# A change to a kernel

A Trainium2 kernel in raw Bass. Each change is traced through the code before it is run; then its result is given, and at the end why.

## The inputs

From the reference program:

~~~python
D_MODEL = 1024
BATCH = 1
SEQ = 1024
DEPTH = 2
DEC_BATCH = 8
DEC_SEQ = 16
PAST_LEN = 1024
CHUNK = 64
N_EVEN = (DEPTH + 1) // 2
N_ODD = DEPTH // 2
EPS = 1e-6
CONV_W = 4
NEG_INF = -1e30
LRU_WIDTH = D_MODEL // 2
LRU_HEADS = 8
LRU_BLOCK = LRU_WIDTH // LRU_HEADS
LRU_C = 8.0
HEAD_DIM = 64
ATT_HEADS = (D_MODEL // 2) // HEAD_DIM
ATT_KV_HEADS = 2
ATT_GROUP = ATT_HEADS // ATT_KV_HEADS
WINDOW = 128
ROT_DIM = HEAD_DIM // 4
ROPE_THETA = 500000.0
ATT_WIDTH = ATT_HEADS * HEAD_DIM
KV_WIDTH = ATT_KV_HEADS * HEAD_DIM
EVEN_IN = 2 * LRU_WIDTH + ATT_WIDTH + 2 * KV_WIDTH + ATT_WIDTH
EVEN_MIX = LRU_WIDTH + ATT_WIDTH
EVEN_SPLITS = (LRU_WIDTH, 2 * LRU_WIDTH, 2 * LRU_WIDTH + ATT_WIDTH,
               2 * LRU_WIDTH + ATT_WIDTH + KV_WIDTH, 2 * LRU_WIDTH + ATT_WIDTH + 2 * KV_WIDTH)
GDN_DK = 128
GDN_DV = 128
GDN_HEADS = D_MODEL // GDN_DV
GDN_KW = GDN_HEADS * GDN_DK
GDN_VW = GDN_HEADS * GDN_DV
GDN_CONV_CH = 2 * GDN_KW + GDN_VW
~~~

The reference program's inputs, by name, type and shape:

~~~text
x_prompt: float32 [1, 1024, 1024]
x_sample: float32 [8, 16, 1024]
state_lru_conv: float32 [1, 8, 3, 512]
state_lru_h: float32 [1, 8, 512]
cache_swa_k: float32 [1, 8, 128, 2, 64]
cache_swa_v: float32 [1, 8, 128, 2, 64]
state_gdn_conv: float32 [1, 8, 3, 3072]
state_gdn_s: float32 [1, 8, 8, 128, 128]
c_prompt: float32 [1, 1024]
c_sample: float32 [8, 1024]
ev_mod_w: float32 [1, 1024, 3072]
ev_mod_b: float32 [1, 3072]
ev_norm_pre: float32 [1, 1024]
ev_norm_post: float32 [1, 1024]
ev_w_in: float32 [1, 1024, 2304]
lru_conv_w: float32 [1, 4, 512]
lru_conv_b: float32 [1, 512]
lru_w_a: float32 [1, 8, 64, 64]
lru_b_a: float32 [1, 512]
lru_w_x: float32 [1, 8, 64, 64]
lru_b_x: float32 [1, 512]
lru_lambda: float32 [1, 512]
swa_sinks: float32 [1, 8]
ev_w_out: float32 [1, 1024, 1024]
od_mod_w: float32 [1, 1024, 3072]
od_mod_b: float32 [1, 3072]
od_norm_pre: float32 [1, 1024]
od_norm_post: float32 [1, 1024]
od_w_in: float32 [1, 1024, 4112]
gdn_conv_w: float32 [1, 4, 3072]
gdn_a_log: float32 [1, 8]
gdn_dt_bias: float32 [1, 8]
gdn_head_norm: float32 [1, 128]
od_w_out: float32 [1, 1024, 1024]
~~~

## The kernel

This version passes the check below. Parts that the changes do not touch are left out, as marked.

~~~python
from contextlib import ExitStack
import numpy as np
import concourse.bass as bass
from concourse import mybir
F32 = mybir.dt.float32
ALU = mybir.AluOpType
ACT = mybir.ActivationFunctionType
AX = mybir.AxisListType
P = 128
D = 1024
KT = D // P
SEQ, NS, DS = 1024, 8, 16
NT = SEQ // P + 1
TOK = NT * P
# ... lines 15 to 17 left out
H = 8
HD = 64
TAPS = 4
PRE = TAPS - 1
# ... lines 22 to 24 left out
EPS = 1e-6
# ... lines 26 to 28 left out
def wait(eng, sem, value):
    eng.wait_ge(sem, value)
    if not isinstance(value, int):
        eng.sem_inc(PASSED[eng.engine], 1)
PASSED = {}
BA_GROUPS = 4
GROUPS, GB = 12, 9
# ... lines 36 to 43 left out
SLOTS = ([3, 3, 2, 3, 2, 3, 2, 3] + [3, 3] + [3, 3]
         + [2, 2] + [2, 2, 2] * 2 + [2, 2, 3] * 3 + [2, 2, 2] + [2, 2, 4]
         + [4, 4, 4])
TAIL = len(SLOTS) - 4
# ... lines 48 to 52 left out
def products(p):
    for i in range(*SPANS[p]):
        if i < UPPER:
            yield 0, GROUPS * 8 - UPPER + i
        else:
# ... lines 58 to 63 stand in the diff
class Count:
    def __init__(self, eng, sem):
        self.eng, self.sem, self.n, self.base = eng, sem, 0, 0
        self.last = sem, 0
    def mark(self, ins):
        self.n += 1
        self.last = self.sem, self.base + self.n
        return ins.then_inc(self.sem, 1)
    def tell(self, ins, sem, value):
        self.last = sem, value
        return ins.then_inc(sem, 1)
    def sync(self):
        wait(self.eng, *self.last)
# ... lines 77 to 88 left out
def nine(eng, count, body):
    c0 = count.n if count else 0
    body(0, 0, 0)
    per = count.n - c0 if count else 0
    body(1, 1, 0)
    body(2, 0, 1)
    with eng.Fori(1, 3) as i:
        if count:
            count.base = (i - 1) * (2 * per)
        body(i * 2 + 1, 1, i)
        body(i * 2 + 2, 0, i + 1)
    if count:
        count.base = 0
        count.n = c0 + 7 * per
    body(7, 1, 3)
    body(8, 0, 4)
def past(t, n):
    return not isinstance(t, int) or t >= n
# ... lines 107 to 111 left out
def encoder(nc, I, O):
    ctx = ExitStack()
    with ctx:
        sem_made = {}
        def sem(name):
            if name not in sem_made:
                sem_made[name] = ctx.enter_context(nc.semaphore(name))
            return sem_made[name]
        ARENA = 53200
        mem = ctx.enter_context(nc.sbuf_tensor("mem", [P, ARENA], F32))
        psum = ctx.enter_context(nc.psum_tensor("psum", [P, 8, 512], F32))
        at = [0]
        def take(*shape):
            n = int(np.prod(shape))
            ap = mem[:, at[0]:at[0] + n]
            at[0] += n
            assert at[0] <= ARENA, at[0]
            if len(shape) > 1:
                names = "abcd"[:len(shape)]
                ap = ap.rearrange(f"p ({' '.join(names)}) -> p {' '.join(names)}",
                                  **{k: s for k, s in zip(names[1:], shape[1:])})
            return ap
        HT = take(KT, TOK)
        YT = take(KT, TOK)
        ident = take(P)
        gate = take(2, D)
# ... lines 138 to 140 left out
        stat = take(16)
        halfneg = take(8)
        fixed_end = at[0]
        X = take(NT, D)
        x_end = at[0]
        def tok(ap, t):
            return ap[:, :, bass.ds(t * P, P)]
        wout_at = at[0]
        wout = take(KT, D)
        yst, xh = take(2, KT, P), take(2, D)
        oj, otmp = take(D), take(D)
# ... lines 152 to 157 left out
        at[0] = wout_at
# ... lines 159 to 176 left out
        at[0] = ring_at
# ... lines 178 to 190 left out
        mx, m2, nm, es, den, d2, rd = (take(8) for _ in range(7))
        att_end = at[0]
# ... lines 193 to 199 stand in the diff
        IDc, LMc = take(32), take(5, 32)
        RR, VN, QE, SP = take(P), take(P), take(P), take(P)
        RR8, VN8, QE8 = take(P), take(P), take(P)
        SQJ, halfpos = take(P), take(NT)
        assert at[0] <= wout_at
        at[0] = wout_at
        wr = take(4, KT, P)
        s1_at = at[0]
        S1 = take(3, TOK)
# ... lines 209 to 214 stand in the diff
        VM = take(2, P)
        KQS = take(2, P)
# ... lines 217 to 219 left out
        hc_at = at[0]
# ... lines 221 to 225 left out
        CB1 = take(3 * H, 1 + NS, PRE)
        assert at[0] <= ARENA
        OO = VB
        at[0] = s1_at
        Z, Z1, Z2, GR = take(2, TOK), take(2, TOK), take(2, TOK), take(3, TOK)
        wba = take(KT, 40)
# ... lines 232 to 245 stand in the diff
        block = ctx.enter_context(nc.Block())
        B = lambda b: psum[:, b, :]
        @block.sync
        def _(sp):
            PASSED[sp.engine] = sem("sp_passed")
            for ap, name in ((ident, "ident"), (cT, "cT"), (npre, "npre")):
                sp.dma_start(ap, I[name]).then_inc(sem("const_in"), 16)
            def mod_rows(l):
# ... lines 254 to 259 left out
                for g in range(4):
                    sp.dma_start(sel[32 * g:32 * g + 9], I["sel"]).then_inc(sem("modb_in"), 16)
                sp.dma_start(npost, I["npost"][l:l + 1, :].broadcast_to([P, D])
                             ).then_inc(sem("modb_in"), 16)
            def mod_loads(l, n):
                if n >= 2:
                    sp.wait_ge(sem("mod_mm"), 6 * l + n - 1)
                sp.dma_start(mw[l][:, n % 2], I["modw"][l, n]).then_inc(sem(f"mw_in{n % 2}"), 16)
            for q, (a, b) in enumerate(X_PIECES):
                sp.dma_start(X[:, a:b], I["x"][:, a:b]).then_inc(sem(f"x_in{q}"), 16)
# ... lines 270 to 323 left out
            sp.dma_start(wout[:, 0:wo_d], I["wout"][0, :, 0:wo_d]).then_inc(sem("wout_in"), 16)
# ... lines 325 to 327 left out
            sp.wait_ge(sem("out0"), 64)
            sp.wait_ge(sem("kout"), 32)
            sp.dma_start(wout[:, wo_d:], I["wout"][0, :, wo_d:]).then_inc(sem("wout_in"), 16)
# ... lines 331 to 333 left out
            sp.wait_ge(sem("x1_done"), NT)
# ... lines 335 to 350 left out
            for q in range(4):
                r = slice(32 * q, 32 * q + 32)
                sp.dma_start(LMc[r], I["lmask"][0:32, 0:5, 0:32]).then_inc(sem("l1_in"), 16)
                sp.dma_start(IDc[r], I["ident"][0:32, 0:32]).then_inc(sem("l1_in"), 16)
# ... lines 355 to 373 left out
            for i in range(3):
                sp.wait_ge(sem("pj_mm"), 3 * i + 3)
                weights(1, ORDER[i])
            def head(h, ahead):
                if not (isinstance(h, int) and h == 0):
# ... lines 379 to 384 stand in the diff
                    sp.wait_ge(sem("pj_mm"), 12 * h + 12)
                    weights(h + 1, 3)
                    sp.wait_ge(sem("eq_ready"), 3 * h + 3)
                    rows(h + 1)
                for i in range(3):
                    if ahead > 1:
                        sp.wait_ge(sem("pj_mm"), 12 * h + 3 * i + 15)
                        weights(h + 2, ORDER[i])
                    if i == 1:
                        sp.wait_ge(sem("sample_dve"), 6 * h + SAMPLE_DVE["state"])
                        sp.dma_start(O["ss"][bass.ds(h, 1)].rearrange("a p s v -> p (a s) v"), SS1
                                     ).then_inc(sem("ss_out"), 16)
                sp.wait_ge(sem("st_ready"), 8 * h + 8)
                sp.dma_start(O["sp"][bass.ds(h, 1)].rearrange("a p v -> p (a v)"), SP
# ... lines 399 to 426 stand in the diff
            sp.wait_ge(sem("ss_out"), 16 * H)
            sp.wait_ge(sem("out1"), 16)
        @block.gpsimd
        def _(pool):
            c = Count(pool, sem("pool_own"))
            PASSED[pool.engine] = sem("pool_passed")
            c.mark(pool.memset(halfneg, -0.5))
            c.sync()
            def norm(l, t, slot):
                T = l * NT + t
                st = lambda q: stat[:, 3 * slot + q:3 * slot + q + 1]
                wait(pool, sem("n_ss"), T + 1)
                c.mark(pool.tensor_scalar(st(1), st(0), 1.0 / D, EPS, ALU.mult, ALU.add))
                c.sync()
                pool.tensor_tensor(st(2), st(1), halfneg[:, 0:1], ALU.pow).then_inc(sem("n_rs"), 1)
# ... lines 442 to 454 left out
            def stage(t):
                if not (isinstance(t, int) and t == 0):
                    wait(pool, sem("qkv_mm"), t)
                pool.tensor_copy(hst, tok(HT, t)).then_inc(sem("hst_ready"), 1)
            def window(t):
# ... lines 460 to 463 left out
                pool.tensor_copy(kw, kT[:, bass.ds(t * P, 2 * P)]).then_inc(sem("kw_ready"), 1)
                if not (isinstance(t, int) and t == 0):
                    wait(pool, sem("pv_mm"), 4 * t)
                pool.tensor_copy(vw, V[:, bass.ds(t, 2)]).then_inc(sem("vw_ready"), 1)
# ... lines 468 to 470 left out
            wait(pool, sem("out0"), 32)
            c.mark(pool.memset(kT[:, 0:P], 0.0))
# ... lines 473 to 498 stand in the diff
            pool.memset(U1[:, :, 0:PRE], 0.0).then_inc(sem("u1_zero"), 1)
            def staged(h):
                wait(pool, sem("dve_step"), DVE_STEP["ca_ready"])
                c.tell(pool.tensor_copy(HCn, CA[:, :, :, bass.ds(h, 1)].rearrange("p q t a -> p q (t a)")),
                       sem("hcn_ready"), h + 1)
            def compact(h):
# ... lines 505 to 509 left out
                c.tell(i, sem("eec_ready"), h + 1)
                c.sync()
            def hist1(h, i):
# ... lines 513 to 515 left out
                pool.tensor_copy(CB1[:, bass.ds(h * 3 + m, 1), 0], U1[:, i:i + 1, SEQ:US]
                                 ).then_inc(sem("hist1"), 1)
# ... lines 518 to 520 left out
                ), sem("hist1"), 6 * h + 2 * i + 2)
# ... lines 522 to 571 left out
            def head(h, ahead=True):
                rest(h, ahead)
                scan(h, ahead)
                if ahead:
                    front(h + 1)
# ... lines 577 to 582 left out
            for i in range(3):
                hist1(0, i)
            compact(0)
            c.sync()
# ... lines 587 to 596 stand in the diff
            def mm(*a, **k):
                return pe.matmul(*a, **k)
            def tr(out, in_, n=P):
                return pe.transpose(out, in_, ident[0:n, 0:n])
            def mod_chunk(l, n, slot, turn, bank):
                pe.wait_ge(sem(f"mw_in{slot}"), 16 * (3 * l + 1) + 16 * turn)
# ... lines 603 to 664 left out
            def gates(m):
                first = isinstance(m, int) and m == 0
# ... lines 667 to 694 left out
            def att(t):
                first = isinstance(t, int) and t == 0
                sample = isinstance(t, int) and t == NT - 1
# ... lines 698 to 727 left out
                def turn(u):
# ... lines 729 to 753 left out
                for u in range(1, 4):
                    turn(u)
# ... lines 756 to 760 left out
            att(7)
# ... lines 762 to 779 stand in the diff
            pe.wait_ge(sem("out_ev"), NT)
# ... lines 781 to 793 left out
            def product(h, j):
# ... lines 795 to 797 left out
                if k == 0:
                    if n == 0:
                        pe.wait_ge(sem(f"w1_in{m}"), 16 * h + 16)
                    if g < 2:
                        if not (isinstance(h, int) and h == 0):
                            pe.wait_ge(sem("z_ev"), 3 * h + g - 1)
                    elif g < 11:
                        pe.wait_ge(sem("pj_ev"), 9 * h + g - 1)
                    else:
                        pe.wait_ge(sem("z_ev"), 3 * h + 1)
                x = mm(B(g % 2)[:, 0:NC], wr[:, m, k], HT[:, k, n * NC:(n + 1) * NC],
                       start=(k == 0), stop=(k == KT - 1))
                if k == KT - 1:
                    x.then_inc(sem("pj_mm"), 1)
# ... lines 812 to 814 left out
            def fill(h, p, ahead):
# ... lines 816 to 821 stand in the diff
                        a = col(m, k)[:, r]
                        x = mm(B(bank)[r, 32 * k:32 * k + 32], a, a, start=True, stop=True)
                return x
            def transposes(bank, m, ks, name, at=0):
                for i, k in enumerate(ks):
                    x = tr(at_(bank, at + i), col(m, k))
# ... lines 828 to 832 left out
            def gram_k(h):
                pe.wait_ge(sem("s1_ready"), 3 * h + 1)
                if not (isinstance(h, int) and h == 0):
                    pe.wait_ge(sem("sample_dve"), 6 * h)
                gram_tiles(5, 0).then_inc(sem("gc_mm"), 1)
            def gram_q(h):
                first = isinstance(h, int) and h == 0
                pe.wait_ge(sem("s1_ready"), 3 * h + 2)
# ... lines 841 to 847 stand in the diff
            def rest(h, ahead):
                first = isinstance(h, int) and h == 0
                lo, hi = range(4), range(4, 8)
                L = 6 * h
# ... lines 852 to 860 stand in the diff
                        pairs(4, 0, 1, (8,), "gq_mm", 2)
                    elif n == 2:
                        pairs(2, 0, 0, lo, "gram_mm")
                    elif n == 3:
# ... lines 865 to 879 left out
                for lv in range(1, 5):
                    n = NT if lv < 4 else NT - 1
                    wait(pe, sem("lv_ready"), 4 * h + lv)
                    if lv == 1:
                        wait(pe, sem("x0_ready"), h + 1)
                    else:
                        wait(pe, sem("n_ev1"), L + lv - 1)
# ... lines 887 to 938 left out
            def scan(h, ahead):
                for k in range(8):
# ... lines 941 to 946 left out
                            pe.wait_ge(sem("sample_dve"), 6 * h + SAMPLE_DVE["kqs"])
# ... lines 948 to 963 left out
                        pe.wait_ge(sem("sample_dve"), 6 * h + SAMPLE_DVE["r"])
                        mm(at_(4, 0), YF[:, 8], RR8, start=True, stop=True).then_inc(sem("sample_mm"), 1)
                    elif k == 3:
                        pe.wait_ge(sem("sample_dve"), 6 * h + SAMPLE_DVE["vn"])
# ... lines 968 to 971 left out
                    mm(at_(6, 2), KD[:, k], VN, start=True, stop=True).then_inc(sem("kv_mm"), 1)
# ... lines 973 to 976 left out
                    mm(at_(7, 1), EQ[:, k], VN, start=True, stop=True).then_inc(sem("o_mm"), 1)
                    if k == 4:
                        pe.wait_ge(sem("sample_dve"), 6 * h + SAMPLE_DVE["vm"])
                        pe.wait_ge(sem("sample_dve"), 6 * h + SAMPLE_DVE["o"])
# ... lines 981 to 984 left out
                    elif k == 6:
                        pe.wait_ge(sem("sample_dve"), 6 * h + SAMPLE_DVE["state"])
# ... lines 987 to 989 left out
            def outputs(h, n, ks, bank):
                pe.wait_ge(sem("on_ready"), 3 * h + n + 1)
                for i, k in enumerate(ks):
                    x = tr(at_(bank, i), OO[:, k])
                x.then_inc(sem("o_tp"), 1)
            def head(h, ahead=True):
                rest(h, ahead)
                scan(h, ahead)
# ... lines 998 to 1008 stand in the diff
            for q in range(3):
# ... lines 1010 to 1012 left out
            i.then_inc(sem("col_tr"), 1)
# ... lines 1014 to 1027 stand in the diff
            PASSED[act.engine] = sem("act_passed")
            wait(act, sem("const_in"), 48)
            act.activation(ctmp, cT, ACT.Tanh, scale=0.5).then_inc(sem("act_step"), 1)
            def square(l, t, slot):
                if l or past(t, 1):
                    wait(act, sem("n_ss"), l * NT + t)
                act.activation(oj, X[:, bass.ds(t, 1)].rearrange("p a d -> p (a d)"), ACT.Square,
                               accum_out=stat[:, 3 * slot:3 * slot + 1]).then_inc(sem("n_ss"), 1)
# ... lines 1036 to 1039 left out
            def scaled(l, t, slot):
# ... lines 1041 to 1043 left out
                act.activation(xh[:, slot], X[:, bass.ds(t, 1)].rearrange("p a d -> p (a d)"), ACT.Copy,
                               scale=stat[:, 3 * slot + 2:3 * slot + 3]).then_inc(sem("n_xh"), 1)
# ... lines 1046 to 1074 left out
            def lru(m):
                first = isinstance(m, int) and m == 0
# ... lines 1077 to 1105 left out
                    wait(act, sem("out0"), 32)
# ... lines 1107 to 1113 left out
            def att(t):
                first = isinstance(t, int) and t == 0
# ... lines 1116 to 1133 left out
                for u in range(4):
                    wait(act, sem("pt_tp"), 4 * t + u + 1)
                    if not first or u >= 2:
                        wait(act, sem("pv_mm"), 4 * t + u - 1)
                    act.activation(PT[:, u % 2].rearrange("p a t -> p (a t)"), B(6 + u % 2), ACT.Copy
                                   ).then_inc(sem("pt_ev"), 1)
            qkv_ev(0)
# ... lines 1141 to 1160 stand in the diff
            nine(act, None, lambda t, slot, turn: norm(1, t, slot))
            act.wait_ge(sem("ba_mm"), 1)
            act.wait_ge(sem("n_tp"), 2 * NT)
            for n in range(3):
                c.mark(act.activation(Z[0:H, 0, n * NC:(n + 1) * NC], B(5 + n)[0:H, 0:NC], ACT.Copy, scale=-1.0))
                c.mark(act.activation(Z[0:H, 1, n * NC:(n + 1) * NC], B(5 + n)[32:40, 0:NC], ACT.Copy))
# ... lines 1167 to 1176 left out
            def leave(h, g):
                first = isinstance(h, int) and h == 0
                m, n = divmod(g, 3)
                bk = B(g % 2)
                wait(act, sem("pj_mm"), 12 * h + g + 1)
                if m == 3:
                    if not first or n >= 2:
                        wait(act, sem("z_ev"), 3 * h + n - 1)
# ... lines 1185 to 1187 left out
                if not first and n == 0:
                    wait(act, sem("s1_ready"), 3 * h + m - 2)
# ... lines 1190 to 1198 left out
            def silu_tanh(h, m):
                wait(act, sem("cv_done"), 3 * h + m + 1)
                wait(act, sem("hist1"), 6 * h + 2 * m + 2)
# ... lines 1202 to 1206 left out
            def between(h, p, ahead):
                for dh, g in ended(p):
                    if ahead or not dh:
# ... lines 1210 to 1215 stand in the diff
                    n = NT if lv < 4 else NT - 1
                    wait(act, sem("w_mm"), L + lv)
                    act.activation(Wc[:, 0:n].rearrange("p c t -> p (c t)"), B(5)[:, 0:32 * n], ACT.Copy
                                   ).then_inc(sem("w_ev"), 1)
                    between(h, 2 * lv - 2, ahead)
                    if lv == 5:
# ... lines 1222 to 1233 left out
            def squares(h, k):
                if k < 8:
                    wait(act, sem("o_ready"), 8 * h + k + 1)
                else:
                    wait(act, sem("sample_dve"), 6 * h + SAMPLE_DVE["o"])
                x = act.activation(SQJ, OO[:, k], ACT.Square, accum_out=sso[:, k:k + 1])
                if k in (3, 7, 8):
                    c.tell(x, sem("sso"), 3 * h + {3: 1, 8: 2, 7: 3}[k])
                else:
                    c.mark(x)
            def scan(h, ahead):
                for k in range(8):
# ... lines 1246 to 1250 left out
                    if k == 2:
                        wait(act, sem("sample_dve"), 6 * h + SAMPLE_DVE["r"])
# ... lines 1253 to 1264 left out
                    if k == 5 and ahead:
                        exponent(h + 1)
# ... lines 1267 to 1275 stand in the diff
            act.wait_ge(sem("dve_step"), DVE_STEP["gl_ready"])
            act.activation(GL[0:H], GL[0:H], ACT.Exp).then_inc(sem("act_step"), 1)
# ... lines 1278 to 1287 left out
            for g in range(GB, GROUPS - 1):
                leave(0, g)
# ... lines 1290 to 1297 stand in the diff
            PASSED[dve.engine] = sem("dve_passed")
# ... lines 1299 to 1333 left out
            def norm(l, t, slot):
                sample = isinstance(t, int) and t == NT - 1
                dve.wait_ge(sem("n_tp"), l * NT + t + 1)
                src = [B(4 + 2 * slot + k // 4)[:, (k % 4) * P:(k % 4 + 1) * P] for k in range(KT)]
# ... lines 1338 to 1381 left out
            def lru(m):
                first = isinstance(m, int) and m == 0
# ... lines 1384 to 1442 left out
            def att(t):
                first = isinstance(t, int) and t == 0
                sample = isinstance(t, int) and t == NT - 1
# ... lines 1446 to 1487 left out
                else:
                    y = YT[:, 4:8, bass.ds(t * P, P)]
                    dve.scalar_tensor_tensor(y, B(3).rearrange("p (j u) -> p j u", j=4), 0.5, y,
                                             ALU.mult, ALU.mult).then_inc(sem("o_ev"), 1)
            rot(0)
# ... lines 1493 to 1513 stand in the diff
            dve.wait_ge(sem("kout"), 32)
            dve.wait_ge(sem("out0"), 64)
            mod_zero()
            dve.wait_ge(sem("modb_in"), 16 * 20)
            nine(dve, c, out0)
            dve.wait_ge(sem("x1_done"), NT)
# ... lines 1520 to 1579 left out
                                         ).then_inc(sem("z_ev"), 1)
            def silu(h, m):
                dve.wait_ge(sem("th1"), 3 * h + m + 1)
                T = U1[:, m, PRE:]
                dve.scalar_tensor_tensor(S1[:, m, 0:SEQ], T[:, 0:SEQ], 1.0, CV[:, m, 0:SEQ],
                                         ALU.add, ALU.mult)
                sm = lambda a: a.rearrange("p (s u) -> p s u", s=NS)[:, :, 0:DS]
                c.tell(dve.scalar_tensor_tensor(S1[:, m, SEQ:].rearrange("p (s u) -> p s u", s=NS),
                                                U1[:, m, US:].rearrange("p (s u) -> p s u", s=NS)[:, :, PRE:],
                                                1.0, sm(CV[:, m, US:]),
                                                ALU.add, ALU.mult), sem("s1_ready"), 3 * h + m + 1)
# ... lines 1591 to 1599 left out
            def between(h, p, ahead):
                for dh, g in ended(p):
                    if g >= GB and (ahead or not dh):
                        gated(h + dh, g - GB)
                for j in range(TAPS):
                    for dh, g in ended(p - 1 - j):
                        if g < GB and ahead:
                            conv(h + 1, g, j)
# ... lines 1608 to 1629 left out
            def keys(h, n):
                a, b, src = ((0, 4, four(2)), (8, 9, four(4, 0, 1)), (4, 8, four(3)))[n]
                dve.wait_ge(sem("tk"), 3 * h + n + 1)
                if n == 0:
                    c.sync()
                dve.tensor_tensor(KD[:, a:b], src, bc(kdc[:, a:b], 2, P), ALU.mult
                                  ).then_inc(sem("kd_ready"), 1)
            def norm_q(h):
                dve.wait_ge(sem("qc_mm"), h + 1)
                c.mark(dve.tensor_tensor(DG, B(6)[:, 0:32 * NT].rearrange("p (c t) -> p c t", t=32),
                                         bc(IDc, 1, NT), ALU.mult))
                c.sync()
                c.mark(dve.tensor_reduce(ssq, DG, AX.X, ALU.add))
                c.sync()
                c.tell(dve.tensor_scalar(f1, ssq, P * EPS, 4 * P * EPS * EPS, ALU.mult, ALU.add),
                       sem("ssq_ready"), h + 1)
            def values(h, n):
                a, b, src = ((8, 9, four(4, 1, 1)), (0, 4, four(4)), (4, 8, four(2)))[n]
# ... lines 1648 to 1653 left out
            def queries(h, n):
                a, b, src = ((8, 9, four(4, 2, 1)), (0, 4, four(3)), (4, 8, four(4)))[n]
# ... lines 1656 to 1658 left out
                dve.tensor_tensor(EQ[:, a:b], src, EE[:, a:b], ALU.mult).then_inc(sem("eq_ready"), 1)
# ... lines 1660 to 1663 left out
            def rest(h, ahead):
                L = 6 * h
# ... lines 1666 to 1672 stand in the diff
                    elif lv == 3:
# ... lines 1674 to 1676 left out
                    between(h, 2 * lv - 2, ahead)
                    if lv == 2:
                        upper(h, 0)
                    elif lv == 3:
                        values(h, 1)
                    elif lv == 4:
                        queries(h, 1)
                    dve.wait_ge(sem("n_mm"), L + lv)
                    dve.wait_ge(sem("x0_ready" if lv == 1 else "n_ev1"), h + 1 if lv == 1 else L + lv - 1)
# ... lines 1686 to 1691 stand in the diff
                dve.wait_ge(sem("n_mm"), L + 5)
                dve.tensor_scalar(XW[32:64, :, 0:32], B(6)[32:64, 0:256].rearrange("p (c t) -> p c t", t=32),
                                  -1.0, None, ALU.mult).then_inc(sem("n_ev1"), 1)
                between(h, 9, ahead)
                between(h, 10, ahead)
# ... lines 1697 to 1705 left out
            def outputs(h, n, a, b, bank):
                dve.wait_ge(sem("o_tp"), 3 * h + n + 1)
                if n == 0:
                    dve.wait_ge(sem("z_ev"), 3 * h + 3)
                y = YT[:, bass.ds(h, 1), a * P:b * P].rearrange("p a t -> p (a t)")
                dve.scalar_tensor_tensor(y, B(bank)[:, 0:(b - a) * P], HN, y, ALU.mult, ALU.mult
                                         ).then_inc(sem("y1_done"), 1)
            def scan(h, ahead):
                for k in range(8):
# ... lines 1715 to 1723 left out
                                                     ALU.mult, ALU.add).then_inc(sem("sample_dve"), 1)
# ... lines 1725 to 1731 left out
                                        ).then_inc(sem("sample_dve"), 1)
                    elif k == 2:
                        dve.wait_ge(sem("sample_mm"), 5 * h + SAMPLE_MM["tr"])
                        dve.tensor_copy(VN8, at_(4, 0)).then_inc(sem("sample_dve"), 1)
                        dve.wait_ge(sem("sample_dve"), 6 * h + SAMPLE_DVE["vn"])
                        dve.tensor_tensor(VM, bc(VN8, 1, 2), bc(M2, 2, P), ALU.mult
                                          ).then_inc(sem("sample_dve"), 1)
# ... lines 1739 to 1755 left out
                    if k == 3:
                        dve.wait_ge(sem("sample_mm"), 5 * h + SAMPLE_MM["o"])
                        dve.tensor_tensor(OO[:, 8], QE8, at_(4, 1), ALU.add).then_inc(sem("sample_dve"), 1)
                    elif k == 5:
# ... lines 1760 to 1762 left out
                        dve.tensor_tensor(ss, ss, psum[:, 2:6, 0:256], ALU.add).then_inc(sem("sample_dve"), 1)
                        dve.wait_ge(sem("o_ready"), 8 * h + 4)
# ... lines 1765 to 1772 stand in the diff
                    if k == 6:
                        outputs(h, 0, 0, 4, 2)
                        outputs(h, 1, 8, 9, 4)
            def head(h, ahead=True):
                rest(h, ahead)
                scan(h, ahead)
                if ahead:
                    front(h + 1)
# ... lines 1781 to 1794 stand in the diff
                    for j in range(TAPS):
# ... lines 1796 to 1800 left out
            for m in range(2):
                silu(0, m)
# ... lines 1803 to 1816 stand in the diff
    return np.ascontiguousarray(v.reshape(-1, P).T)
# ... lines 1818 to 1847 left out
    for lv in range(7):
# ... lines 1849 to 1913 left out
def _read_out(r):
# ... lines 1915 to 1917 left out
    cb1 = r["cb1"].reshape(P, H, 3, 1 + NS, PRE).transpose(3, 4, 2, 1, 0).reshape(1 + NS, PRE, 3 * D)
# ... lines 1919 to 1927 left out
def kernel(**inputs):
# ... lines 1929 to 1932 left out
    ins = {k: nc.dram_tensor(k, v.shape, F32, kind="ExternalInput").ap() for k, v in arrays.items()}
# ... lines 1934 to 1937 left out
~~~

## The check

Each version is built for the chip and then run in the instruction-level simulator with its race detector on. The run must end, and the outputs must be finite and agree with the reference within bounds. A version can fail by a data race, a semaphore race, a deadlock, NaN or inf, wrong values, a read of memory that it has not written, or a refusal by the build. The simulator fills memory that was never written with NaN and refuses most reads of bytes that still belong to an earlier tile.

## Change 1, to the kernel above

~~~diff
--- before.py
+++ after.py
@@ -58,6 +58,14 @@
             yield 1, i - UPPER
 def ended(p):
     return [(dh, j // 8) for dh, j in products(p) if j % 8 == 7] if p >= 0 else []
+EARLY = (0, 1, 2, 3, 8)
+LATE = (4, 5, 6, 7)
+FIRST = 3
+def shares(p):
+    if p >= FIRST:
+        for i in range(2 * (p - FIRST), 2 * (p - FIRST) + 2):
+            yield divmod(i, KT - 1)
+assert 2 * (len(SLOTS) - FIRST) == 2 * len(EARLY) * (KT - 1)
 SLOT_OF = {g: p for p in range(len(SLOTS)) for dh, g in ended(p) if dh}
 TANH = {SLOT_OF[2] + TAPS + 1: 0, SLOT_OF[5] + TAPS + 1: 1, len(SLOTS) - 1: 2}
 assert SLOT_OF[8] + TAPS <= len(SLOTS) - 1
@@ -193,7 +201,7 @@
         at[0] = fixed_end
         U1 = take(3, UW)
         CV = take(3, UW)
-        assert at[0] >= fixed_end + 6 * D
+        zt_at = at[0]
         zt = take(2, NC)
         HN, M8, M2 = take(1), take(NS), take(2)
         ssk, ssq, kk, r2, vs, kdc, f1, f2, fo, sso = (take(NT) for _ in range(10))
@@ -209,6 +217,7 @@
         ee_at = at[0]
         EE = take(NT, P)
         UM = take(NT - 1, P)
+        kd_at = at[0]
         KD, VB, EQ, YF = take(NT, P), take(NT, P), take(NT, P), take(NT, P)
         XW = take(NT - 1, 64)
         SS1 = take(NS, P)
@@ -232,14 +241,17 @@
         reset = take(TOK)
         nega, dtb, GL = take(1), take(1), take(16)
         assert at[0] <= hc_at
+        at[0] = wout_at
+        wout1a = take(3, D)
         at[0] = fixed_end
-        wout1a = take(6, D)
+        wout1b, oj1 = take(5, D), take(D)
+        assert at[0] <= zt_at
+        at[0] = wout_at + 3 * D
+        otmp1 = take(D)
         at[0] = ee_at
-        wout1b = take(2, D)
-        at[0] = wout_at
-        yst1, oj1, otmp1 = take(2, KT, P), take(D), take(D)
-        at[0] = s1_at
         XT = take(2, D)
+        assert at[0] <= kd_at
+        PART = HT.rearrange("p k t -> p (k t)").rearrange("p (t d) -> p t d", d=D)
         x1_dram = nc.dram_tensor("x1_dram", (P, NT, D), F32, kind="Internal").ap()
         row_dram = nc.dram_tensor("row_dram", (H, TOK), F32, kind="Internal").ap()
         eg_dram = nc.dram_tensor("eg_dram", (H, 16), F32, kind="Internal").ap()
@@ -379,6 +391,13 @@
                     sp.wait_ge(sem("ss_out"), 16 * h)
                 sp.dma_start(SS1, I["gs"][bass.ds(h, 1)].rearrange("a p s v -> p (a s) v")
                              ).then_inc(sem("ss_in"), 16)
+                if not ahead:
+                    sp.wait_ge(sem("pj_mm"), 12 * H - 3)
+                    sp.dma_start(wout1a, I["wout"][1, :, 0:3]).then_inc(sem("wout1_in"), 16)
+                    sp.wait_ge(sem("s1_ready"), 3 * H)
+                    sp.dma_start(wout1b, I["wout"][1, :, 3:8]).then_inc(sem("wout1_in"), 16)
+                    sp.wait_ge(sem("hist1"), 6 * H)
+                    sp.dma_start(O["cb1"], CB1).then_inc(sem("out1"), 16)
                 if ahead:
                     sp.wait_ge(sem("s1_ready"), 3 * h + 3)
                     history(h + 1)
@@ -399,28 +418,19 @@
                              ).then_inc(sem("sp_out"), 16)
             tiles(sp, None, H - 2, lambda h: head(h, 2))
             head(H - 2, 1)
-            sp.wait_ge(sem("hist1"), 6 * H)
-            sp.dma_start(O["cb1"], CB1).then_inc(sem("out1"), 16)
-            sp.wait_ge(sem("s1_ready"), 3 * H)
-            sp.dma_start(wout1a, I["wout"][1, :, 0:6]).then_inc(sem("wout1_in"), 16)
+            def residual(i):
+                if i >= 2:
+                    sp.wait_ge(sem(f"y_out{i % 2}"), 16 * (i // 2))
+                sp.dma_start(XT[:, i % 2], x1_dram[:, (EARLY + LATE)[i]]).then_inc(sem(f"xt_in{i % 2}"), 16)
+            head(H - 1, 0)
             sp.wait_ge(sem("eq_ready"), 3 * H)
             sp.wait_ge(sem("w_ev"), 6 * H)
-            sp.dma_start(wout1b, I["wout"][1, :, 6:8]).then_inc(sem("wout1_in"), 16)
-            head(H - 1, 0)
-            sp.wait_ge(sem("y1_done"), 3 * H)
-            def residual(t, slot, turn):
-                if not (isinstance(turn, int) and turn == 0):
-                    wait(sp, sem(f"y_out{slot}"), 16 * turn)
-                sp.dma_start(XT[:, slot], x1_dram[:, bass.ds(t, 1)].rearrange("p a d -> p (a d)")
-                             ).then_inc(sem(f"xt_in{slot}"), 16)
-            def last(t, slot, turn):
-                if not (isinstance(t, int) and t == NT - 1):
-                    residual(t + 1, 1 - slot, turn + slot)
-                wait(sp, sem("x1_done"), NT + t + 1)
-                sp.dma_start(O["y"][:, bass.ds(t, 1)].rearrange("p a d -> p (a d)"), XT[:, slot]
-                             ).then_inc(sem(f"y_out{slot}"), 16)
-            residual(0, 0, 0)
-            nine(sp, None, last)
+            residual(0)
+            for i, t in enumerate(EARLY + LATE):
+                if i < NT - 1:
+                    residual(i + 1)
+                sp.wait_ge(sem("x1_done"), NT + i + 1)
+                sp.dma_start(O["y"][:, t], XT[:, i % 2]).then_inc(sem(f"y_out{i % 2}"), 16)
             sp.wait_ge(sem("y_out0"), 16 * 5)
             sp.wait_ge(sem("y_out1"), 16 * 4)
             sp.wait_ge(sem("sp_out"), 16 * H)
@@ -473,26 +483,28 @@
             c.mark(pool.memset(V[:, 0], 0.0))
             c.sync()
             tiles(pool, None, NT - 1, window)
-            def stationary(l, t, slot, stage_to):
-                if l or past(t, 2):
-                    wait(pool, sem("out_mm"), l * NT + t - 1)
-                pool.tensor_copy(stage_to[:, slot], tok(YT, t)).then_inc(sem("yst_ready"), 1)
-            def out(l, t, slot, stage_to):
+            def stationary(t, slot):
+                if past(t, 2):
+                    wait(pool, sem("out_mm"), t - 1)
+                pool.tensor_copy(yst[:, slot], tok(YT, t)).then_inc(sem("yst_ready"), 1)
+            def out_stats(T, slot):
+                st = lambda q: stat[:, 6 + 5 * slot + q:7 + 5 * slot + q]
+                wait(pool, sem("o_ss"), T + 1)
+                c.mark(pool.tensor_tensor(st(2), st(0), st(1), ALU.add))
+                c.sync()
+                c.mark(pool.tensor_scalar(st(3), st(2), 1.0 / D, EPS, ALU.mult, ALU.add))
+                c.sync()
+                pool.tensor_tensor(st(4), st(3), halfneg[:, 0:1], ALU.pow).then_inc(sem("o_rs"), 1)
+            def out(t, slot):
                 if not (isinstance(t, int) and t == NT - 1):
-                    stationary(l, t + 1, 1 - slot, stage_to)
-                st = lambda q: stat[:, 6 + 5 * slot + q:7 + 5 * slot + q]
-                wait(pool, sem("o_ss"), l * NT + t + 1)
-                c.mark(pool.tensor_tensor(st(2), st(0), st(1), ALU.add))
-                c.sync()
-                c.mark(pool.tensor_scalar(st(3), st(2), 1.0 / D, EPS, ALU.mult, ALU.add))
-                c.sync()
-                pool.tensor_tensor(st(4), st(3), halfneg[:, 0:1], ALU.pow).then_inc(sem("o_rs"), 1)
+                    stationary(t + 1, 1 - slot)
+                out_stats(t, slot)
             wait(pool, sem("o_ev"), NT)
             wait(pool, sem("rope_done"), NT)
             wait(pool, sem("kout"), 32)
             wait(pool, sem("out0"), 64)
-            stationary(0, 0, 0, yst)
-            nine(pool, c, lambda t, slot, turn: out(0, t, slot, yst))
+            stationary(0, 0)
+            nine(pool, c, lambda t, slot, turn: out(t, slot))
             nine(pool, c, lambda t, slot, turn: norm(1, t, slot))
             wait(pool, sem("n_tp"), 2 * NT)
             wait(pool, sem("x1_out"), 16)
@@ -587,10 +599,8 @@
             front(0)
             tiles(pool, c, H - 1, head)
             head(H - 1, False)
-            wait(pool, sem("y1_done"), 3 * H)
-            wait(pool, sem("z_ev"), 3 * H)
-            stationary(1, 0, 0, yst1)
-            nine(pool, c, lambda t, slot, turn: out(1, t, slot, yst1))
+            for i in range(NT):
+                out_stats(NT + i, i % 2)
         @block.tensor
         def _(pe):
             PASSED[pe.engine] = sem("pe_passed")
@@ -762,18 +772,17 @@
             att(8)
             pe.wait_ge(sem("o_ev"), NT)
             pe.wait_ge(sem("wout_in"), 32)
-            def out(l, t, slot, st, w):
-                T = l * NT + t
-                pe.wait_ge(sem("yst_ready"), T + 1)
-                if past(T, 2):
-                    pe.wait_ge(sem("out_ev"), T - 1)
+            def out(t, slot):
+                pe.wait_ge(sem("yst_ready"), t + 1)
+                if past(t, 2):
+                    pe.wait_ge(sem("out_ev"), t - 1)
                 for n in range(2):
                     for k in range(KT):
-                        i = mm(B(2 * slot + n), st[:, slot, k], w(k)[:, n * 512:(n + 1) * 512],
+                        i = mm(B(2 * slot + n), yst[:, slot, k], wout[:, k, n * 512:(n + 1) * 512],
                                start=(k == 0), stop=(k == KT - 1))
                 i.then_inc(sem("out_mm"), 1)
             def out0(t, slot, turn):
-                out(0, t, slot, yst, lambda k: wout[:, k])
+                out(t, slot)
                 if not (isinstance(t, int) and t in (0, 7, 8)):
                     mod_chunk(1, t - 1, 1 - slot, turn + slot - 1, 5 - slot)
             nine(pe, None, out0)
@@ -816,6 +825,37 @@
                 for dh, j in products(p):
                     if ahead or not dh:
                         product(h + dh, j)
+                if not ahead:
+                    for u, k in shares(p):
+                        share(u, k)
+            w1out = lambda k: wout1a[:, k] if k < 3 else wout1b[:, k - 3]
+            def share(u, k):
+                t, n = EARLY[u // 2], u % 2
+                if k == 0:
+                    if u == 0:
+                        pe.wait_ge(sem("y1_done"), 3 * H - 3)
+                        pe.wait_ge(sem("z_ev"), 3 * H)
+                        pe.wait_ge(sem("wout1_in"), 32)
+                    elif u >= 2:
+                        pe.wait_ge(sem("part_ev"), u - 1)
+                x = mm(B(n), YT[:, k, t * P:(t + 1) * P], w1out(k)[:, n * 512:(n + 1) * 512],
+                       start=(k == 0), stop=(k == KT - 2))
+                if k == KT - 2:
+                    x.then_inc(sem("part_mm"), 1)
+            def out1(i, t, ks):
+                if i == 0:
+                    pe.wait_ge(sem("part_ev"), 2 * len(EARLY))
+                elif i == 1:
+                    pe.wait_ge(sem("sample_dve"), 6 * H)
+                else:
+                    pe.wait_ge(sem("out_ev"), NT + i - 1)
+                for n in range(2):
+                    for k in ks:
+                        if k == KT - 1:
+                            pe.wait_ge(sem("y1_done"), 3 * H - 1 if t in EARLY else 3 * H)
+                        x = mm(B(4 * (i % 2) + n), YT[:, k, t * P:(t + 1) * P],
+                               w1out(k)[:, n * 512:(n + 1) * 512], start=(k == ks[0]), stop=(k == ks[-1]))
+                x.then_inc(sem("out_mm"), 1)
             def gram_tiles(bank, m):
                 for k in range(NT):
                     for r in strips:
@@ -841,7 +881,8 @@
                 if not first:
                     pe.wait_ge(sem("st_ready"), 8 * h)
                 gram_tiles(6, 1).then_inc(sem("qc_mm"), 1)
-                if not first:
+            def turn_k(h):
+                if not (isinstance(h, int) and h == 0):
                     pe.wait_ge(sem("y1_done"), 3 * h - 1)
                 transposes(2, 0, range(4), "tk")
                 transposes(4, 0, (8,), "tk")
@@ -852,9 +893,11 @@
                 def extra(n):
                     if n == 0:
                         if not first:
-                            pe.wait_ge(sem("y1_done"), 3 * h)
+                            outputs(h - 1, 2, range(4, 8), 3)
+                    elif n == 1:
+                        if not first:
+                            wait(pe, sem("y1_done"), 3 * h)
                         transposes(3, 0, hi, "tk")
-                    elif n == 1:
                         pe.wait_ge(sem("s1_ready"), 3 * h + 3)
                         pe.wait_ge(sem("kd_ready"), 3 * h + 2)
                         transposes(4, 2, (8,), "tv", 1)
@@ -998,11 +1041,18 @@
                 if ahead:
                     gram_k(h + 1)
                     fill(h, TAIL + 1, ahead)
+                    turn_k(h + 1)
+                    fill(h, TAIL + 2, ahead)
                     gram_q(h + 1)
-                    fill(h, TAIL + 2, ahead)
-                outputs(h, 2, range(4, 8), 3)
-                if ahead:
                     fill(h, TAIL + 3, ahead)
+                else:
+                    for p in (1, 2, 3):
+                        fill(h, TAIL + p, ahead)
+                    for i, t in enumerate(EARLY):
+                        out1(i, t, (KT - 1,))
+                    outputs(h, 2, range(4, 8), 3)
+                    for i, t in enumerate(LATE):
+                        out1(len(EARLY) + i, t, range(KT))
             for j in range(BA_GROUPS * KT):
                 product(0, j)
             pe.wait_ge(sem("act_step"), ACT_STEP["rows_ready"])
@@ -1014,14 +1064,10 @@
             for j in range(BA_GROUPS * KT, GROUPS * KT - UPPER):
                 product(0, j)
             gram_k(0)
+            turn_k(0)
             gram_q(0)
             tiles(pe, None, H - 1, head)
             head(H - 1, False)
-            pe.wait_ge(sem("y1_done"), 3 * H)
-            pe.wait_ge(sem("z_ev"), 3 * H)
-            pe.wait_ge(sem("wout1_in"), 32)
-            nine(pe, None, lambda t, slot, turn: out(1, t, slot, yst1,
-                                                       lambda k: wout1a[:, k] if k < 6 else wout1b[:, k - 6]))
         @block.scalar
         def _(act):
             c = Count(act, sem("act_own"))
@@ -1141,20 +1187,21 @@
             tiles(act, c, 7, att)
             att(7)
             att(8)
-            def out(l, t, slot, junk):
-                T = l * NT + t
+            def out(T, slot, src, junk):
                 for n in range(2):
                     if n == 0:
-                        wait(act, sem("out_mm"), T + 1)
                         if past(T, 1):
                             wait(act, sem("o_ss"), T)
                     st = 6 + 5 * slot + n
-                    i = act.activation(junk[:, n * 512:(n + 1) * 512], B(2 * slot + n), ACT.Square,
+                    i = act.activation(junk[:, n * 512:(n + 1) * 512], src(n), ACT.Square,
                                        accum_out=stat[:, st:st + 1])
                     if n == 0:
                         c.mark(i)
                 i.then_inc(sem("o_ss"), 1)
-            nine(act, c, lambda t, slot, turn: out(0, t, slot, oj))
+            def out0(t, slot):
+                wait(act, sem("out_mm"), t + 1)
+                out(t, slot, lambda n: B(2 * slot + n), oj)
+            nine(act, c, lambda t, slot, turn: out0(t, slot))
             wait(act, sem("x1_done"), NT)
             wait(act, sem("o_ss"), NT)
             square(1, 0, 0)
@@ -1210,6 +1257,12 @@
                         leave(h + dh, g)
                 if ahead and p in TANH:
                     silu_tanh(h + 1, TANH[p])
+                if not ahead:
+                    for u, k in shares(p):
+                        if k == KT - 2:
+                            wait(act, sem("part_mm"), u + 1)
+                            act.activation(PART[:, EARLY[u // 2], (u % 2) * 512:(u % 2 + 1) * 512], B(u % 2),
+                                           ACT.Copy).then_inc(sem("part_ev"), 1)
             def rest(h, ahead):
                 L = 6 * h
                 for lv in range(1, 6):
@@ -1267,9 +1320,8 @@
             def head(h, ahead=True):
                 rest(h, ahead)
                 scan(h, ahead)
-                if ahead:
-                    for p in (1, 2, 3):
-                        between(h, TAIL + p, ahead)
+                for p in (1, 2, 3):
+                    between(h, TAIL + p, ahead)
             at_ = lambda bk, i: B(bk)[:, i * P:(i + 1) * P]
             for g in range(BA_GROUPS):
                 leave(0, g)
@@ -1290,8 +1342,13 @@
             silu_tanh(0, 2)
             tiles(act, c, H - 1, head)
             head(H - 1, False)
-            wait(act, sem("pj_mm"), GROUPS * H)
-            nine(act, c, lambda t, slot, turn: out(1, t, slot, oj1))
+            for i, t in enumerate(EARLY + LATE):
+                if t in EARLY:
+                    wait(act, sem("part_sum"), i + 1)
+                    out(NT + i, i % 2, lambda n: PART[:, t, n * 512:(n + 1) * 512], oj1)
+                else:
+                    wait(act, sem("out_mm"), NT + i + 1)
+                    out(NT + i, i % 2, lambda n: B(4 * (i % 2) + n), oj1)
         @block.vector
         def _(dve):
             c = Count(dve, sem("dve_own"))
@@ -1493,21 +1550,25 @@
             tiles(dve, c, 7, att)
             att(7)
             att(8)
-            def out(l, t, slot, x, tmp):
-                T = l * NT + t
-                w = 1 if isinstance(t, int) and t == NT - 1 else 0
+            def out(T, slot, sample, src, x, tmp, evicts=True):
+                w = 1 if sample else 0
                 if past(T, 1):
                     dve.wait_ge(sem("x1_done"), T)
                 dve.wait_ge(sem("o_rs"), T + 1)
                 rs = stat[:, 10 + 5 * slot:11 + 5 * slot]
-                c.mark(dve.scalar_tensor_tensor(tmp[:, 0:512], B(2 * slot), rs, gate[:, w, 0:512],
+                c.mark(dve.scalar_tensor_tensor(tmp[:, 0:512], src(0), rs, gate[:, w, 0:512],
                                                 ALU.mult, ALU.mult))
-                dve.scalar_tensor_tensor(tmp[:, 512:], B(2 * slot + 1), rs, gate[:, w, 512:],
-                                         ALU.mult, ALU.mult).then_inc(sem("out_ev"), 1)
-                dve.wait_ge(sem("out_ev"), T + 1)
+                i = dve.scalar_tensor_tensor(tmp[:, 512:], src(1), rs, gate[:, w, 512:], ALU.mult, ALU.mult)
+                if evicts:
+                    c.tell(i, sem("out_ev"), T + 1)
+                else:
+                    c.mark(i)
+                c.sync()
                 dve.tensor_tensor(x, x, tmp, ALU.add).then_inc(sem("x1_done"), 1)
             def out0(t, slot, turn):
-                out(0, t, slot, X[:, bass.ds(t, 1)].rearrange("p a d -> p (a d)"), otmp)
+                sample = isinstance(t, int) and t == NT - 1
+                out(t, slot, sample, lambda n: B(2 * slot + n),
+                    X[:, bass.ds(t, 1)].rearrange("p a d -> p (a d)"), otmp)
                 if not (isinstance(t, int) and t in (0, 7, 8)):
                     mod_chunk(1, t - 1, 5 - slot)
             dve.wait_ge(sem("o_ev"), NT)
@@ -1666,7 +1727,9 @@
                 for lv in range(1, 5):
                     n = NT if lv < 4 else NT - 1
                     if lv == 1:
-                        keys(h, 2)
+                        norm_q(h)
+                        if not (isinstance(h, int) and h == 0):
+                            outputs(h - 1, 2, 4, 8, 3)
                     elif lv == 2:
                         values(h, 0)
                         queries(h, 0)
@@ -1686,6 +1749,8 @@
                     dve.tensor_tensor(XY[:, :, 0:n], XY[:, :, 0:n],
                                       psum[:, 6:8, 0:32 * n].rearrange("p a (c t) -> p a c t", t=32),
                                       ALU.subtract).then_inc(sem("n_ev1"), 1)
+                    if lv == 1:
+                        keys(h, 2)
                     between(h, 2 * lv - 1, ahead)
                 queries(h, 2)
                 between(h, 8, ahead)
@@ -1765,8 +1830,6 @@
                         normed(h, 0, 0, 4)
                         dve.wait_ge(sem("sample_dve"), 6 * h + SAMPLE_DVE["o"])
                         normed(h, 1, 8, 9)
-                    elif k == 7 and ahead:
-                        silu(h + 1, 1)
                     if ahead and k in (3, 4, 5):
                         exponents(h + 1, 3 * (k - 3), 3 * (k - 2))
                     between(h, 13 + 3 * k, ahead)
@@ -1781,14 +1844,12 @@
                     between(h, TAIL + 1, ahead)
                     keys(h + 1, 0)
                     keys(h + 1, 1)
+                    silu(h + 1, 1)
                     between(h, TAIL + 2, ahead)
                 dve.wait_ge(sem("o_ready"), 8 * h + 8)
                 normed(h, 2, 4, 8)
                 if ahead:
-                    norm_q(h + 1)
                     between(h, TAIL + 3, ahead)
-                outputs(h, 2, 4, 8, 3)
-                if ahead:
                     silu(h + 1, 2)
             for g in range(GROUPS - 1):
                 if g < GB:
@@ -1803,14 +1864,27 @@
             front(0)
             keys(0, 0)
             keys(0, 1)
-            norm_q(0)
             silu(0, 2)
             tiles(dve, c, H - 1, head)
             head(H - 1, False)
-            def last(t, slot, turn):
-                dve.wait_ge(sem(f"xt_in{slot}"), 16 * turn + 16)
-                out(1, t, slot, XT[:, slot], otmp1)
-            nine(dve, c, last)
+            def partial(i):
+                t = EARLY[i]
+                dve.wait_ge(sem("out_mm"), NT + i + 1)
+                if i == 0:
+                    dve.wait_ge(sem("part_ev"), 2 * len(EARLY))
+                p = PART[:, t].rearrange("p (a d) -> p a d", a=2)
+                b = psum[:, 4 * (i % 2):4 * (i % 2) + 2]
+                dve.tensor_tensor(p, p, b, ALU.add).then_inc(sem("part_sum"), 1)
+            partial(0)
+            for i, t in enumerate(EARLY + LATE):
+                if i == 1:
+                    outputs(H - 1, 2, 4, 8, 3)
+                if i + 1 < len(EARLY):
+                    partial(i + 1)
+                dve.wait_ge(sem(f"xt_in{i % 2}"), 16 * (i // 2) + 16)
+                early = t in EARLY
+                src = (lambda n: PART[:, t, n * 512:(n + 1) * 512]) if early else (lambda n: B(4 * (i % 2) + n))
+                out(NT + i, i % 2, t == NT - 1, src, XT[:, i % 2], otmp1, not early)
 def _rows(w):
     return np.ascontiguousarray(w.reshape(KT, P, -1).transpose(1, 0, 2))
 def _cols(v):
~~~

### Trace

1. Hunks in order.
- Constants: `EARLY`, `LATE`, `FIRST`, `shares(p)`.
- Arena: `zt_at`, `kd_at`; `wout1a` 3D at `wout_at`; `wout1b` 5D plus `oj1` at `fixed_end`; `otmp1`; `XT` at `ee_at`; `PART` laid over HT.
- SP: weight loads and the `cb1` store move into the last head; the residual loop is unrolled.
- Pool: layer-1 staging is dropped; `out_stats` stays.
- PE: `share`, `out1`, `turn_k`; `outputs(h-1,2)` goes into `extra(0)`; a new tail.
- ACT: PART eviction (`part_ev`); layer-1 squares read PART or PSUM.
- DVE: `out` gains `evicts`; `norm_q`, `keys(h,2)`, `outputs(..,2,..)` and `silu(h+1,1)` move; `partial` adds bank pairs 0-1 or 4-5 into PART (`part_sum`).

2. Share schedule. SLOTS has 8+2+2+2+6+9+3+3+3 = 38 entries. 2*(38-3) = 70 and 2*5*7 = 70, so the assert holds. p=3 gives (0,0),(0,1); p=6 gives (0,6), where u=0 is complete, and (1,0); p=37 gives i=68,69, which is (9,5),(9,6). Ten chains, so `part_mm` and `part_ev` both end at 10. TAIL is 34, so the PE and ACT loops over `TAIL + 1..3` reach 35, 36, 37. `wait(act, sem("part_mm"), u + 1)` pairs with each chain, and chain u waits `part_ev` u-1 before reusing bank u%2. u=2 needs part_ev 1, so bank 0 has been evicted.

3. Does PART overwrite HT while projections still read it? HT is 8*1152 = 9216 floats, and PART is 9*1024 = 9216. Share 0 waits `z_ev` 3*H, which follows the last projection group of head 7. ACT writes PART only after `part_mm` 1. No HT reader remains among the printed lines.

4. Weight loads. `wout1a` covers wr slots 0 to 2, and `pj_mm` 12*8-3 = 93 is the end of g=8 of head 7, the last group with m<3. `wout1b` covers U1/CV. Its load now goes out before the `hist1` wait, so could Pool still be reading U1? `silu_tanh(7,2)` waits `hist1` 6*7+4+2 = 48 before the tanh, and `silu(7,2)` waits `th1` before `s1_ready` 24. SP's `s1_ready` wait therefore covers the history reads. For space, 5D+D = 6D is asserted against `zt_at`, the amount the old assert required.

5. XT sits at `ee_at`, with 2048 floats against EE+UM = 1152+1024 = 2176. `eq_ready` 24 and `w_ev` 48 stand before the first residual load. In the loop, i=1 issues residual(2), which waits y_out0 16; the store of i=0 is already queued. Final totals are 5*16 and 4*16. These match.

6. Head boundary. DVE `outputs(h-1,2,4,8,3)` in rest(h) waits `o_tp` 3h. PE gives it in `extra(0)` after `on_ready` 3h, which DVE's `normed(h-1,2)` raises before rest(h). `extra(1)` then waits `y1_done` 3h before reusing bank 3, and DVE's `keys(h,2)` comes later. No cycle shows here.

7. `norm_q` now reads bank 6 inside rest, after `silu(h,2)`. Is bank 6 kept until that read ends? The level-1 products land in `psum[:, 6:8]`. The printed PE waits there are `lv_ready` and `x0_ready`; their producers and the code between lines 887 and 938 are left out. This ordering cannot be decided from the printed lines.

8. `silu(h+1,1)` moved behind `keys(h+1,1)`. PE now runs gram_k, turn_k, fill, then gram_q, which waits `s1_ready`. DVE's keys need only `tk` from turn_k, so the silu is reached and gram_q proceeds.

9. Tail of the last head, semaphore by semaphore. Layer 0 leaves `out_mm` = 9, `out_ev` = 9, `x1_done` = 9, `o_ss` = 9. PE confirms 9 with `pe.wait_ge(sem("out_ev"), NT)`.
 - PE out1(0, t=0): waits `part_ev` 10 and `y1_done` 23, writes banks 0 and 1, out_mm = 10.
 - PE out1(1, t=1): waits `sample_dve` 48 (the state add reading banks 2 to 5), writes banks 4 and 5, out_mm = 11. `y1_done` 23 also covers the bank 4 read of outputs(7,1).
 - PE out1(2, t=2): takes `pe.wait_ge(sem("out_ev"), NT + i - 1)`, which is out_ev >= 10.

10. Who raises `out_ev` to 10? DVE's partial(0) waits out_mm 10, adds banks 0 and 1 into PART, and increments only `part_sum`. DVE loop i=0 calls partial(1), giving part_sum 2. It then calls `out(NT + 0, 0, ..., otmp1, not early)`. t=0 is in EARLY, so `evicts` is False, and the branch is `c.mark(i)`, which increments `dve_own`. `x1_done` becomes 10 and `out_ev` stays 9.

11. Could the next DVE trip help? At i=1, `outputs(H - 1, 2, 4, 8, 3)` waits `o_tp` 3*7+3 = 24. PE issues that transpose only after all five EARLY out1 calls, so DVE stops there while PE is stuck at i=2. Even without this stop, partial(2) waits out_mm 12, which out1(2) would produce.

12. Does that `outputs` wait alone form a cycle, had `out_ev` been counted by the adds? partial(2) sits behind it, PE out1(4) needs out_ev 12, which is the add of i=2, and PE's outputs(7,2) is behind out1(4). Two adds permit only out1(2) and out1(3). So as placed, this order would matter as well. The present code halts earlier, at out1(2).

13. Is another increment of `out_ev` possible? The only DVE increment in the diff is `c.tell(i, sem("out_ev"), T + 1)` under `if evicts`. First reached at i=5, it needs out_mm 15. It claims value 15, while its own count would be 10, so the numbering also lacks five increments. The old layer-1 code waited exactly `out_ev` T+1 after each of its own increments, which leaves no room for a hidden extra one.

14. Other engines. ACT finishes the squares for i=0, and for i=1 since part_sum = 2, then waits part_sum 3. Pool waits `o_ss` 12. SP has stored only the first tile or tiles and waits `x1_done` 11. All five queues are blocked, and no pending DMA increments any of these semaphores.

15. Weighing. The `out_ev` wait is certain on every schedule: PE needs 10, the count is 9, and its next increment lies behind PE's own later work. The bank 6 question of step 7 is only possible and rests on unseen lines, though it would be met earlier if real. Forecast: the run stops in the last head's tail with PE at out1(2).

Verdict before the run: it deadlocks (chance of passing: 3 in 100).

### Result

The version deadlocked.

~~~text
DeadlockException: Deadlock detected!
simulate(): machine quiescent with 19 timeline(s) still parked — deadlock:
  core 0 I-1064: parked on SemWait { wait: SyncWait { sync_type: semaphore, id: 173, ant_name: Some("o_ss"), wait_mode: sem_ge_imm, wait_value: Some(12), wait_reg: None }, receive_overhead_ns: 35 }
  core 0 I-389: parked on SemWait { wait: SyncWait { sync_type: semaphore, id: 131, ant_name: Some("x1_done"), wait_mode: sem_ge_imm, wait_value: Some(11), wait_reg: None }, receive_overhead_ns: 0 }
  core 0 I-5064: parked on SemWait { wait: SyncWait { sync_type: semaphore, id: 207, ant_name: Some("out_ev"), wait_mode: sem_ge_imm, wait_value: Some(10), wait_reg: None }, receive_overhead_ns: 12 }
[cut]
~~~

## Trying a fix

Steps 10 and 12 found it: I-5064 wants `out_ev` 10, which `partial` never raises; I-1064 and I-389 follow. The add must raise it, with `partial(2)` before `outputs`. Likewise late squares lack proof that `stat` was consumed two tiles earlier; `x1_done` supplies that. The message is cut.

~~~diff
--- before.py
+++ after.py
@@ -1345,7 +1345,8 @@
             for i, t in enumerate(EARLY + LATE):
                 if t in EARLY:
-                    wait(act, sem("part_sum"), i + 1)
+                    wait(act, sem("out_ev"), NT + i + 1)
                     out(NT + i, i % 2, lambda n: PART[:, t, n * 512:(n + 1) * 512], oj1)
                 else:
+                    wait(act, sem("x1_done"), NT + i - 1)
                     wait(act, sem("out_mm"), NT + i + 1)
                     out(NT + i, i % 2, lambda n: B(4 * (i % 2) + n), oj1)
@@ -1875,11 +1876,11 @@
                 p = PART[:, t].rearrange("p (a d) -> p a d", a=2)
                 b = psum[:, 4 * (i % 2):4 * (i % 2) + 2]
-                dve.tensor_tensor(p, p, b, ALU.add).then_inc(sem("part_sum"), 1)
+                dve.tensor_tensor(p, p, b, ALU.add).then_inc(sem("out_ev"), 1)
             partial(0)
             for i, t in enumerate(EARLY + LATE):
+                if i + 1 < len(EARLY):
+                    partial(i + 1)
                 if i == 1:
                     outputs(H - 1, 2, 4, 8, 3)
-                if i + 1 < len(EARLY):
-                    partial(i + 1)
                 dve.wait_ge(sem(f"xt_in{i % 2}"), 16 * (i // 2) + 16)
                 early = t in EARLY
~~~

Five adds bring `out_ev` from 9 to 14, so the first late eviction makes the 15 that `c.tell` names. `partial(2)` gives 12, which frees `out1(4)` and then the transposes. The `x1_done` wait names tile i-2, which never needs the later square, so it adds no cycle. The main remaining risk is the hidden ordering of bank 6 around the moved `norm_q`, or another race in the tail that the deadlock concealed. Chance of passing: 77 in 100.

The patched version passed the check.

The run confirms the `out_ev` raised by the add, the place of `partial(2)` before `outputs`, and the `x1_done` wait only together; no run tried that wait alone, and the version was not run on a chip. It cures the deadlock and gives up no share. "late squares lack proof" is too broad: at i=7 and i=8 the `out_ev` 15 and 16 behind `out_mm` already order them, so only i=5 and i=6 need it. PE could instead wait `part_sum` for the banks of early tiles, if the `out_ev` values of the late tiles, the one in `c.tell` included, were lowered by five; with PE's order unchanged, `partial(2)` would still have to stand before `outputs`.

## Why change 1 failed

The rule comes from the code: each `out_ev` wait needs its increments to come from work that does not depend on that wait. Before the change, each layer-1 `out` raised `out_ev` in its second product, so every wait on a freed bank pair had its own count. The add is now what finishes reading the banks of an early tile, so raising `out_ev` there is a true release.

The added `x1_done` wait follows a second rule, that a `stat` column is rewritten only after its last reader; it is not needed for this deadlock. A chip would hang too: the Trainium skill's "Debugging Trainium Hangs" lists an unsatisfiable set of semaphore waits as a cause (not run).

The trace in hindsight. Steps 9, 10 and 12 decided it, and they hold. The message confirms the waits that steps 9 and 14 derived for PE, SP and Pool. Step 12's second cycle was real in the printed order; the patched version removes it by placing DVE's `outputs` behind `partial(2)`, with PE's order unchanged. Step 13's missing five increments are supplied by `partial`. Step 7 rested on left-out lines; the patched version leaves that code alone and passed, so the simulator raised nothing there. Step 9's reading of `sample_dve` 48 as the state add also rests on left-out lines.

To carry over. When some trips of a loop stop raising a bank-release semaphore, recount it for every remaining wait, and check that whatever now frees the bank raises the semaphore on which the bank's next writer waits. Then compare both engines' order of any transpose and its eviction placed among those trips.
